# A change to a kernel

A Trainium2 kernel in Tile. Each change is traced through the code before it is run; then its result is given, and at the end why.

## The inputs

From the reference program:

~~~python
D_MODEL = 1024
BATCH = 1
SEQ = 512
DEPTH = 2
N_MIXERS = 2
N_HEADS = 4
QK_DIM = D_MODEL // (2 * N_HEADS)
V_DIM = D_MODEL // N_HEADS
CHUNK = 128
GATE_CAP = 15.0
CONV_WIDTH = 3
D_FF = 4 * D_MODEL
EPS = 1e-6
N_MLSTM_LAYERS = (DEPTH + 1) // 2
N_CONV_LAYERS = DEPTH // 2
QK_COLS = N_HEADS * QK_DIM
MLSTM_IN = 2 * QK_COLS + 2 * D_MODEL + 2 * N_HEADS
CONV_IN = 3 * D_MODEL
kernel_name = "hybrid_mlstm_shortconv_sqrelu"
_drawn_inputs = setup_inputs
def setup_inputs(seed: int = 0) -> dict:
    key = jax.random.key(seed)
    ks = jax.random.split(key, 12)
    f32 = jnp.float32
    x = jax.random.normal(ks[0], (BATCH, SEQ, D_MODEL), f32)
    norm_g = 1.0 + 0.05 * jax.random.normal(ks[1], (DEPTH, 4, D_MODEL), f32)
    w_in_mlstm = jax.random.normal(ks[2], (N_MLSTM_LAYERS, D_MODEL, MLSTM_IN), f32) * D_MODEL ** -0.5
    i_bias = -3.0 + 0.1 * jax.random.normal(ks[3], (N_MLSTM_LAYERS, N_HEADS), f32)
    f_bias = (jnp.linspace(3.0, 6.0, N_HEADS, dtype=f32)[None, :]
              + 0.1 * jax.random.normal(ks[4], (N_MLSTM_LAYERS, N_HEADS), f32))
    b_gates_mlstm = jnp.concatenate([i_bias, f_bias], axis=-1)
    g_hnorm = 1.0 + 0.05 * jax.random.normal(ks[5], (N_MLSTM_LAYERS, D_MODEL), f32)
    w_out_mlstm = jax.random.normal(ks[6], (N_MLSTM_LAYERS, D_MODEL, D_MODEL), f32) * D_MODEL ** -0.5
    w_in_conv = jax.random.normal(ks[7], (N_CONV_LAYERS, D_MODEL, CONV_IN), f32) * D_MODEL ** -0.5
    w_conv = jax.random.normal(ks[8], (N_CONV_LAYERS, CONV_WIDTH, D_MODEL), f32) * CONV_WIDTH ** -0.5
    w_out_conv = jax.random.normal(ks[9], (N_CONV_LAYERS, D_MODEL, D_MODEL), f32) * D_MODEL ** -0.5
    w_mlp_up = jax.random.normal(ks[10], (DEPTH, D_MODEL, D_FF), f32) * D_MODEL ** -0.5
    w_mlp_down = jax.random.normal(ks[11], (DEPTH, D_FF, D_MODEL), f32) * D_FF ** -0.5
    return {"x": x, "norm_g": norm_g, "w_in_mlstm": w_in_mlstm, "b_gates_mlstm": b_gates_mlstm,
            "g_hnorm": g_hnorm, "w_out_mlstm": w_out_mlstm, "w_in_conv": w_in_conv,
            "w_conv": w_conv, "w_out_conv": w_out_conv, "w_mlp_up": w_mlp_up,
            "w_mlp_down": w_mlp_down}
def setup_inputs(seed=0):
    import zlib
    import numpy as np
    out = dict(_drawn_inputs(seed))
    spreads = {}
    factors = {}
    for name, (base, spread) in spreads.items():
        noise = np.random.default_rng([zlib.crc32(name.encode()), seed]).standard_normal(out[name].shape)
        drawn = base * np.exp(spread * noise) if base else spread * noise
        out[name] = __import__('jax').numpy.asarray(drawn.astype(out[name].dtype))
    for name, factor in factors.items():
        out[name] = (out[name] * factor).astype(out[name].dtype)
    return out
~~~

## The kernel

This version passes the check below. Lines that stand in the diff are not repeated here, as marked.

~~~python
from contextlib import ExitStack
import concourse.bass as bass
import concourse.tile as tile
from concourse import mybir
from concourse.masks import make_identity
from concourse._compat import with_exitstack
F32 = mybir.dt.float32
F32R = mybir.dt.float32r
BF16 = mybir.dt.bfloat16
AF = mybir.ActivationFunctionType
ALU = mybir.AluOpType
P = 128
D = 1024
S = 512
NT = S // P
KO = D // P
H = 4
DK = 128
DV = 256
VA = DV + 1
QK = H * DK
FF = 4 * D
G = 4
# ... lines 24 to 35 stand in the diff
    tc: tile.TileContext,
    x: bass.AP,
    norm_g: bass.AP,
    w_in_mlstm: bass.AP,
    b_gates: bass.AP,
    g_hnorm: bass.AP,
    w_out_mlstm: bass.AP,
    w_in_conv: bass.AP,
    w_conv: bass.AP,
    w_out_conv: bass.AP,
    w_up: bass.AP,
    w_dn: bass.AP,
    out: bass.AP,
):
    nc = tc.nc
    x2, out2 = x[0], out[0]
# ... lines 52 to 57 stand in the diff
        return psum("pu", 4)
    def pd():
        return psum("pd", 2)
    def pt():
        return psum("pt", 2)
    def half_kb(dtype=F32, n=512):
        return big.tile([P, n], dtype, tag="t2", name="t2", bufs=NT2)
    def split(dst_hi, dst_lo, src):
        hi = nc.scalar.copy(dst_hi, src)
        lo = nc.vector.tensor_tensor(
# ... lines 68 to 92 stand in the diff
                step(BLOCK * (t1 - t0) / NT / 4)
# ... lines 94 to 100 stand in the diff
    queue = []
    def put_off(us, fn):
        queue.append([us, fn])
    def step(us):
        for item in queue:
            item[0] -= us
        while queue and queue[0][0] <= 0:
            queue.pop(0)[1]()
    def flush(n=0):
        while len(queue) > n:
            queue.pop(0)[1]()
    def proj_T_many(sources, xT, then, pb):
        n = min(pb, len(sources))
        ws = [cols_piece(*src) for src in sources[:n]]
        os = [pu() if i < 4 else pd() for i in range(n)]
        for t0, t1 in STEPS:
            flush(NT - t1)
            for i in range(n):
                proj_T(os[i], ws[i], xT, t0, t1)
                if t1 == NT:
                    then(i, os[i])
        for i in range(n, len(sources)):
            w = cols_piece(*sources[i])
            o = pu()
            proj_T(o, w, xT, 0, NT)
            then(i, o)
    ident = const.tile([P, P], F32, name="ident")
    make_identity(nc, ident)
    mhalf = const.tile([P, 2], F32, name="mhalf")
    nc.vector.memset(mhalf, -0.5)
    def gain(i, k):
        g = const.tile([P, D], F32, tag="gain", name="gain", bufs=2)
        nc.sync.dma_start(g, norm_g[i, k].partition_broadcast(P))
        return g
    def small(n=1):
        return const.tile([P, n], F32, tag="small", name="small", bufs=16)
    def rstd_of(ms, n=2):
        r = small()
        nc.vector.scalar_tensor_tensor(
            out=r, in0=ms[:, 0:1], scalar=EPS, in1=ms[:, 1:2], op0=ALU.add, op1=ALU.add
        )
        for i in range(2, n):
            nc.vector.tensor_tensor(out=r, in0=r, in1=ms[:, i : i + 1], op=ALU.add)
# ... lines 144 to 163 stand in the diff
        ms = small(2)
        for hf, hs in enumerate(halves()):
            part_ms(xt[:, hs], ms, hf)
        r = rstd_of(ms)
        xns = []
        for hs, gh in zip(halves(), g if isinstance(g, list) else [g[:, hs] for hs in halves()]):
            xn = half_kb()
            ins = nc.vector.scalar_tensor_tensor(
                out=xn, in0=xt[:, hs], scalar=r, in1=gh, op0=ALU.mult, op1=ALU.mult
            )
            xns.append(xn)
        def turn():
            for q, xn in enumerate(xns):
                tp = pt()
                for k in range(4):
# ... lines 179 to 187 stand in the diff
        put_off(late, turn)
    def add_normed(yg, ms, xt, store):
        r = rstd_of(ms, len(yg))
        for hs, y in yg:
            nc.vector.scalar_tensor_tensor(
                out=xt[:, hs], in0=y, scalar=r, in1=xt[:, hs], op0=ALU.mult, op1=ALU.add
# ... lines 194 to 203 stand in the diff
        parts = [halves() for _ in range(NT)]
        if ends:
            parts[NT - 1] = halves()[:1] + halves(4)[2:]
        ygs = [[] for _ in range(NT)]
        mss = [None] * NT
        def ks(o, t, cs, k0, k1):
            hf, c0 = divmod(cs.start, 512)
            n = cs.stop - cs.start
            for k in range(k0, k1):
# ... lines 213 to 219 stand in the diff
                )
        def done(o, t, cs):
            n = cs.stop - cs.start
            step(BLOCK * n / 512)
            i = len(ygs[t])
            if i == 0:
                mss[t] = small(len(parts[t]))
            yg = half_kb(n=n)
            ygs[t].append((cs, yg))
            last = i == len(parts[t]) - 1
            o = o[:, 0:n]
            if accs is None:
                part_ms(o, mss[t], i)
                nc.vector.tensor_tensor(out=yg, in0=o, in1=g[:, cs], op=ALU.mult)
            else:
                y = accs[t][:, cs]
                nc.vector.tensor_tensor(out=y, in0=y, in1=o, op=ALU.add)
                part_ms(y, mss[t], i)
                eng = nc.vector if ends and t == NT - 1 else nc.gpsimd
                eng.tensor_tensor(out=yg, in0=y, in1=g[:, cs], op=ALU.mult)
            if last:
                tail(t, ygs[t], mss[t])
        for hf in range(2):
            ws[hf] = [
                piece(
                    wm[r0 + 2 * i * P : r0 + 2 * (i + 1) * P, halves()[hf]].rearrange(
                        "(k p) m -> p k m", p=P
                    ),
                    2,
                )
                for i in range(4)
            ]
            os = [pd() for _ in range(2)]
            first = KO - 2 if hf == 0 else 0
            for t in range(2):
                ks(os[t], t, parts[t][hf], 0, first)
            for t in range(2):
                ks(os[t], t, parts[t][hf], first, KO)
                done(os[t], t, parts[t][hf])
        for t in range(2, NT):
            for cs in parts[t]:
                o = pd()
# ... lines 262 to 271 stand in the diff
        return wi[2 * i * P : 2 * (i + 1) * P, c0 : c0 + 512].rearrange("(k p) m -> p k m", p=P)
    def v_half(hf, ws, before, after):
        for t in range(NT):
            before(t)
            o = pu()
            for ko in range(KO):
                if ko % 2 == 0:
# ... lines 279 to 291 stand in the diff
            )
            after(t)
    grow = const.tile([1, D], F32, tag="gain", name="grow", bufs=2)
# ... lines 295 to 303 stand in the diff
    gps = [pu() for _ in range(2)]
    for hs, o in zip(halves(), gps):
        nc.tensor.matmul(o, ones, grow[:, hs], start=True, stop=True)
    normed, turn = pre_norm(0, xs[0], gps, xT, None)
    with tc.issue_after(normed):
        ws = [halved(raws[0], 2)]
    hi, lo = turn()
    def next_x(t):
        if t + 1 < NT:
            if t > 0:
                load_x(t + 1)
            pre_norm(t + 1, xs[t + 1], g0, xT, 2.6)
    with tc.issue_after(hi), tc.issue_after(lo):
        ws.append(halved(raws[1], 2))
        for hs, o in zip(halves(), gps):
            nc.scalar.copy(g0[:, hs], o)
# ... lines 320 to 326 stand in the diff
            graw,
# ... lines 328 to 334 stand in the diff
            gw[:, :, 32 * e : 32 * e + H],
            gw[:, :, 64 + 32 * e : 64 + 32 * e + H],
            graw[:, :, e * H : (e + 1) * H],
        )
    bg = const.tile([P, 1], F32, name="bg")
    nc.gpsimd.memset(bg, 0.0)
    bcol = b_gates[0].rearrange("(n one) -> n one", one=1)
    later(nc.sync.dma_start(bg[0:H, :], bcol[0:H]))
    later(nc.sync.dma_start(bg[32 : 32 + H, :], bcol[H : 2 * H]))
    bgc = const.tile([P, 1], F32, name="bgc")
    later(
        nc.vector.tensor_scalar(out=bgc, in0=bg, scalar1=1.0 / CAP, scalar2=None, op0=ALU.mult)
    )
    qT = [None] * H
    kT = [None] * H
    qk = [None] * H
    gp = pd()
    for ko in range(KO):
        for part in range(2):
# ... lines 354 to 367 stand in the diff
            nc.vector.tensor_copy(qk[h][:, 0, :], o)
            qT[h] = qk[h][:, 0, :]
    qkw = []
    def qk_blocks(i0, i1):
        for i in range(i0, i1):
            while len(qkw) < min(2 * H, i + 3):
                h, q = len(qkw) // 2, len(qkw) % 2
                qkw.append(cols_piece(wi, (0 if q else QK) + h * DK))
            o = pu()
# ... lines 377 to 388 stand in the diff
    nc.vector.tensor_tensor(out=glow, in0=gp[0:GR, :], in1=glow, op=ALU.add)
    nc.scalar.activation(th, glow, AF.Tanh, bias=bgc[0:GR], scale=1.0 / CAP)
    thi, thf = th[0:H, :], th[32:GR, :]
    e, u, lnu, nb = rows(), rows(), rows(), rows()
    nc.scalar.activation(e, thf, AF.Exp, scale=-CAP)
    nc.vector.tensor_scalar(out=u, in0=e, scalar1=1.0, scalar2=None, op0=ALU.add)
    nc.scalar.activation(lnu, u, AF.Ln)
    nc.vector.tensor_scalar(out=u, in0=u, scalar1=1.0, scalar2=None, op0=ALU.subtract)
    nc.vector.reciprocal(u, u)
    nc.vector.tensor_tensor(out=e, in0=e, in1=u, op=ALU.mult)
    nc.vector.tensor_tensor(out=lnu, in0=lnu, in1=e, op=ALU.mult)
    reset = rows()
    nc.gpsimd.memset(reset, 1.0)
    nc.gpsimd.memset(reset.rearrange("h (c l) -> h c l", l=P)[:, :, 0:1], 0.0)
    nc.vector.tensor_tensor_scan(nb, reset, lnu, 0.0, op0=ALU.mult, op1=ALU.add)
    T1 = half_kb()
    nc.gpsimd.memset(T1, 0.0)
    a = T1[0:H, :]
    nc.vector.scalar_tensor_tensor(
        out=a, in0=thi, scalar=CAP, in1=nb, op0=ALU.mult, op1=ALU.add
    )
    M = rows()
    mprev = const.tile([H, NT + 1], F32, name="mprev")
    nc.gpsimd.memset(mprev, 0.0)
    for c in range(NT):
        cs = slice(c * P, (c + 1) * P)
        nc.vector.tensor_tensor_scan(
            M[:, cs], a[:, cs], a[:, cs], mprev[:, c : c + 1], op0=ALU.max, op1=ALU.max
        )
        last = slice((c + 1) * P - 1, (c + 1) * P)
        nc.vector.tensor_tensor(
            out=mprev[:, c + 1 : c + 2], in0=M[:, last], in1=nb[:, last], op=ALU.subtract
        )
    def by_chunk(r):
        return r.rearrange("h (c l) -> h c l", l=P)
    M3 = by_chunk(M)
    nc.vector.tensor_tensor(
        out=by_chunk(T1[32 : 32 + H, :]),
        in0=mprev[:, 0:NT].unsqueeze(2).broadcast_to([H, NT, P]),
        in1=M3,
        op=ALU.subtract,
    )
    nc.vector.tensor_tensor(out=T1[64 : 64 + H, :], in0=nb, in1=M, op=ALU.subtract)
    nc.vector.tensor_tensor(
        out=by_chunk(T1[96 : 96 + H, :]),
        in0=by_chunk(a),
        in1=M3[:, :, P - 1 : P].broadcast_to([H, NT, P]),
        op=ALU.subtract,
    )
    qk_blocks(1, 4)
    cps = pt()
    for c in range(NT):
        nc.tensor.transpose(cps[:, c * P : (c + 1) * P], T1[:, c * P : (c + 1) * P], ident)
    cp4 = cps.rearrange("p (c q m) -> p c q m", c=NT, q=4)
    acol = const.tile([P, NT, H], F32, name="acol")
    nc.scalar.copy(acol, cp4[:, :, 0, 0:H])
    ecol = const.tile([P, NT, 3, H], F32, name="ecol")
    nc.scalar.activation(ecol, cp4[:, :, 1:4, 0:H], AF.Exp)
    qk_blocks(4, 5)
    lastp = half_kb(n=P)
    nc.gpsimd.tensor_copy(lastp, ident[:, P - 1 : P].to_broadcast([P, P]))
    dps = pt()
    nc.tensor.matmul(dps[:, 0 : NT * H], lastp, ecol[:, :, 0, :], start=True, stop=True)
    dec = const.tile([P, NT, H], F32, name="dec")
    nc.vector.tensor_copy(dec.rearrange("p c h -> p (c h)"), dps[:, 0 : NT * H])
    M2 = big.tile([P, S], F32R, tag="t2", name="M2", bufs=NT2)[0:GR, :]
    nc.gpsimd.memset(M2.bitcast(F32), 0.0)
    split(M2[0:H, :], M2[32:GR, :], M)
    sel = big.tile([P, H, P], F32R, tag="t2", name="sel", bufs=NT2)[0:GR, :, :]
    nc.gpsimd.memset(sel.bitcast(F32), 0.0)
    for h in range(H):
        for p0 in (0, 32):
            nc.vector.tensor_copy(
# ... lines 462 to 468 stand in the diff
        mb = pt()
        nc.tensor.matmul(mb, sel[:, h, :], M2, start=True, stop=True)
        for c in range(NT):
            nc.scalar.activation(
                DT[:, h, c, :],
                mb[:, c * P : (c + 1) * P],
                AF.Exp,
                bias=acol[:, c, h : h + 1],
                scale=-1.0,
            )
        nc.gpsimd.affine_select(
            out=DT[:, h, :, :],
            in_=DT[:, h, :, :],
            compare_op=ALU.is_ge,
            fill=0.0,
            base=0,
            pattern=[[0, NT], [1, P]],
            channel_multiplier=-1,
# ... lines 487 to 496 stand in the diff
        for h in range(H):
            nc.tensor.matmul(
# ... lines 499 to 505 stand in the diff
        )
        if c < NT - 1:
            kp = pd()
# ... lines 509 to 515 stand in the diff
            )
# ... lines 517 to 527 stand in the diff
            else:
                ep = pd()
                nc.tensor.matmul(ep[:, 0:VA], qT[h][:, cs], C[h], start=True, stop=True)
                nc.scalar.mul(comb[c][:, h, :], ep[:, 0:VA], ecol[:, c, 0, h : h + 1])
                nc.vector.tensor_tensor(
                    out=comb[c][:, h, :], in0=comb[c][:, h, :], in1=ip[:, 0:VA], op=ALU.add
                )
# ... lines 535 to 543 stand in the diff
                    nc.vector.scalar_tensor_tensor(
                        out=Cn,
                        in0=C[h],
                        scalar=dec[:, c, h : h + 1],
                        in1=vp[:, 0:VA],
                        op0=ALU.mult,
                        op1=ALU.add,
                    )
                C[h] = Cn
        hs = slice(2 * hf, 2 * hf + 2)
        r = small(2)
        den = comb[c][:, hs, DV:VA].rearrange("p h one -> p (h one)")
        nc.vector.scalar_tensor_tensor(
            out=r, in0=den, scalar=-1.0, in1=ecol[:, c, 1, hs], op0=ALU.mult, op1=ALU.max
        )
        nc.vector.tensor_tensor(out=r, in0=r, in1=den, op=ALU.max)
        nc.vector.reciprocal(r, r)
        ms = small(2)
        for i in range(2):
            nc.scalar.activation(
                junk(DV), comb[c][:, 2 * hf + i, 0:DV], AF.Square, scale=float(DV) ** -0.5,
                accum_out=ms[:, i : i + 1],
            )
        f = small(2)
        nc.vector.tensor_tensor(out=f, in0=r, in1=r, op=ALU.mult)
        nc.vector.tensor_tensor(out=f, in0=f, in1=ms, op=ALU.mult)
        nc.vector.tensor_scalar(out=f, in0=f, scalar1=EPS, scalar2=None, op0=ALU.add)
        nc.gpsimd.tensor_tensor(out=f, in0=f, in1=mhalf, op=ALU.pow)
        nc.vector.tensor_tensor(out=f, in0=f, in1=r, op=ALU.mult)
        for i in range(2):
            hh = comb[c][:, 2 * hf + i, 0:DV]
            nc.vector.tensor_scalar(
                out=hh, in0=hh, scalar1=f[:, i : i + 1], scalar2=None, op0=ALU.mult
            )
    vrow = half_kb(n=P)[0:32, :]
    nc.sync.dma_start(vrow[0:24, :], w_conv[0].rearrange("k (j p) -> (k j) p", p=P))
    nc.sync.dma_start(vrow[24:32, :], g_hnorm[0].rearrange("(j p) -> j p", p=P))
    vps = pt()
# ... lines 582 to 588 stand in the diff
        put_off(late, lambda: gated(j, sg))
    def gated(j, sg):
        h, e0 = j // 2, (j % 2) * P
        tp = pt()
        for c in range(NT):
            nc.tensor.transpose(tp[:, c * P : (c + 1) * P], comb[c][:, h, e0 : e0 + P], ident)
        pr = half_kb()
# ... lines 596 to 603 stand in the diff
            core(t - 1, 0)
    v_half(1, [piece(v_src(1, i), 2) for i in range(4)], lambda t: None, scores_and_core)
    for j in range(KO):
        w = cols_piece(wi, 2 * QK + D + j * P)
        o = pu()
        proj_T(o, w, xT, 0, NT)
# ... lines 610 to 687 stand in the diff
            us["c"] = half_kb()
            nc.scalar.copy(us["c"], o)
        elif what == 1:
            u = half_kb(n=S + 2)
            nc.gpsimd.memset(u[:, 0:2], 0.0)
            nc.vector.tensor_tensor(out=u[:, 2:], in0=o, in1=us["c"], op=ALU.mult)
            y = half_kb()
            nc.vector.tensor_scalar(
                out=y, in0=u[:, 0:S], scalar1=vcol[:, j : j + 1], scalar2=None, op0=ALU.mult
            )
            for k in range(1, 3):
                nc.vector.scalar_tensor_tensor(
                    out=y,
                    in0=u[:, k : k + S],
                    scalar=vcol[:, 8 * k + j : 8 * k + j + 1],
                    in1=y,
                    op0=ALU.mult,
                    op1=ALU.add,
                )
            us["y"] = y
# ... lines 708 to 721 stand in the diff
    "w_conv", "w_out_conv", "w_mlp_up", "w_mlp_down",
]
_OUTS = [((1, 512, 1024), "float32")]
def kernel(**inputs):
    import numpy as _np
    import concourse.bacc as _bacc
    import concourse.tile as _tile
    from concourse import mybir as _mybir
    from concourse.bass_utils import run_bass_kernel_spmd as _run
    nc = _bacc.Bacc("TRN2", target_bir_lowering=False, num_devices=1)
    arrays, args = {}, []
    for name in _INS:
        a = _np.ascontiguousarray(inputs[name])
        arrays[f"in_{name}_dram"] = a
        args.append(nc.dram_tensor(f"in_{name}_dram", a.shape, _mybir.dt.from_np(a.dtype), kind="ExternalInput").ap())
    for i, (shape, dtype) in enumerate(_OUTS):
        dt = _mybir.dt.from_np(_np.dtype(dtype))
        args.append(nc.dram_tensor(f"out_{i}_dram", shape, dt, kind="ExternalOutput").ap())
    with _tile.TileContext(nc) as tc:
        tile_hybrid_trunk(tc, *args)
    r = _run(nc, [arrays], core_ids=[0])
    got = tuple(r.results[0][f"out_{i}_dram"] for i in range(len(_OUTS)))
    return got[0]
~~~

## The check

Each version is built for the chip and then run in the instruction-level simulator with its race detector on. The run must end, and the outputs must be finite and agree with the reference within bounds. A version can fail by a data race, a semaphore race, a deadlock, NaN or inf, wrong values, a read of memory that it has not written, or a refusal by the build. The simulator fills memory that was never written with NaN and refuses most reads of bytes that still belong to an earlier tile. Tile gives a tile its slot at its first write; tiles of one tag take their slots in the order in which the code first writes them, while other ready work may be reordered; a deadlock over slots is found when the kernel is built. The race detector takes semaphore waits and drains, with what follows from them, as order. Queue order serves between TensorE's matmuls and transposes, except in the row-tile case below; on another engine it does not order a compute instruction's write after an earlier compute instruction's read, whatever the distance. It also counts as data races, when nothing orders them, two engines on one PSUM bank and 32-partition quadrant, reads included; two matmuls from different row tiles of one tiling mode into one bank and quadrant; and two Pool instructions in which different Q7 cores both read or both write the same 16 partitions, the cores being counted from each operand's start partition. A wait on an engine's compute instruction covers its earlier compute instructions. Most reads of SBUF or PSUM bytes last written under another tensor's name are refused, padding included.

## Change 1, to the kernel above

~~~diff
--- before.py
+++ after.py
@@ -24,12 +24,14 @@
 CAP = 15.0
 EPS = 1e-6
 STEPS = ((0, 2), (2, 4))
-NRAW = 2
-WSPLIT = 1
-NW = 9
+NU = 15
+NHB = 4
+NRAW = 7
 NT2 = 8
 LATE = 10.4
 BLOCK = 5.2
+PROD = 2.86
+AHEAD = 3
 @with_exitstack
 def tile_hybrid_trunk(
     ctx: ExitStack,
@@ -52,6 +54,7 @@
     const = ctx.enter_context(tc.tile_pool(name="const", bufs=1))
     big = ctx.enter_context(tc.tile_pool(name="big", bufs=1))
     ps = ctx.enter_context(tc.tile_pool(name="ps", bufs=1, space=bass.MemoryType.PSUM))
+    dram = ctx.enter_context(tc.tile_pool(name="dram", bufs=1, space=bass.MemoryType.DRAM))
     def psum(tag, bufs):
         return ps.tile([P, 512], F32, tag=tag, name=tag, bufs=bufs)
     def pu():
@@ -68,25 +71,33 @@
             out=dst_lo, in0=src, in1=dst_hi.bitcast(F32), op=ALU.subtract
         )
         return hi.ins, lo.ins
-    def load(src, a, tag="raw", bufs=NRAW):
-        raw = big.tile([P, 1024], F32, tag=tag, name="raw", bufs=bufs)
+    def unit(shape, dtype=F32):
+        return big.tile([P] + shape, dtype, tag="u", name="u", bufs=NU)
+    def pair(dtype=F32R):
+        return big.tile([P, 2, 2, 2, 256], dtype, tag="hb", name="hb", bufs=NHB)
+    def raw_tile(shape, dtype=F32):
+        return big.tile([P] + shape, dtype, tag="raw", name="raw", bufs=NRAW)
+    def load(src, a):
+        raw = raw_tile([1024])
         nc.sync.dma_start(raw.rearrange("p (a b) -> p a b", a=a), src)
         return raw
     def piece(src, a):
         return halved(load(src, a), a)
     def halved(raw, a):
-        w = big.tile([P, 2, 1024], F32R, tag="w", name="w", bufs=NW)
-        for hs in halves(WSPLIT):
-            split(w[:, 0, hs], w[:, 1, hs], raw[:, hs])
+        w = unit([2, 1024], F32R)
+        split(w[:, 0, :], w[:, 1, :], raw)
         return w.rearrange("p s (a b) -> p s a b", a=a)
     def cols_piece(wm, c0):
         return piece(wm[:, c0 : c0 + P].rearrange("(ko p) m -> p ko m", p=P), KO)
     def mm3(o, lhs, rhs, first, last):
         lh, ll = lhs
         rh, rl = rhs
-        nc.tensor.matmul(o, lh, rh, start=first, stop=False)
-        nc.tensor.matmul(o, lh, rl, start=False, stop=False)
-        nc.tensor.matmul(o, ll, rh, start=False, stop=last)
+        nc.tensor.matmul(o, lh, rh, start=first, stop=False, skip_group_check=True)
+        nc.tensor.matmul(o, lh, rl, start=False, stop=False, skip_group_check=True)
+        nc.tensor.matmul(o, ll, rh, start=False, stop=last, skip_group_check=True)
+    def rows_of(hT, k, t):
+        c = (t % 2) * P
+        return [hT[k // 2][:, i, t // 2, k % 2, c : c + P] for i in range(2)]
     def proj_T(o, w, xT, t0, t1):
         for ko in range(KO):
             if ko % 2 == 0:
@@ -94,7 +105,7 @@
             mm3(
                 o[:, t0 * P : t1 * P],
                 (w[:, 0, ko, :], w[:, 1, ko, :]),
-                (xT[0][:, t0:t1, ko, :], xT[1][:, t0:t1, ko, :]),
+                [xT.f[i][ko // 4][:, ko % 4, t0 * P : t1 * P] for i in range(2)],
                 ko == 0,
                 ko == KO - 1,
             )
@@ -144,20 +155,57 @@
         nc.gpsimd.tensor_tensor(out=r, in0=r, in1=mhalf[:, 0:1], op=ALU.pow)
         return r
     def junk(n):
-        return big.tile([P, n], BF16, tag="junk", name="junk", bufs=2)
+        return big.tile([P, n], BF16, tag="junk", name="junk", bufs=1)
     def part_ms(src, ms, i):
         n = src.shape[-1]
         nc.scalar.activation(
             junk(n), src, AF.Square, scale=float(D) ** -0.5, accum_out=ms[:, i : i + 1]
         )
-    def x_tile():
-        return big.tile([P, H * VA], F32, tag="xr", name="xr", bufs=4)
-    def acc_tile():
-        return big.tile([P, H * VA], F32, tag="acc", name="acc", bufs=4)
-    def new_xT():
-        return [
-            big.tile([P, NT, KO, P], F32R, tag=f"xT{s}", name=f"xT{s}", bufs=1) for s in range(2)
-        ]
+    class Plain:
+        def __init__(self):
+            self.f = [[unit([4, S], F32R) for _ in range(2)] for _ in range(2)]
+        def take(self, t, q, tp):
+            c = slice(t * P, (t + 1) * P)
+            return split(
+                self.f[0][q][:, :, c], self.f[1][q][:, :, c], tp.rearrange("p (k n) -> p k n", k=4)
+            )
+    class Seven:
+        def __init__(self):
+            self.f = {}
+            self.keep = [None, None]
+            self.first = None
+        def part(self, name, c, src):
+            if name not in self.f:
+                self.f[name] = unit([2, 4, 256], F32R)
+            f = self.f[name]
+            split(f[:, 0, :, c], f[:, 1, :, c], src)
+        def take(self, t, q, tp):
+            c = slice((t % 2) * P, (t % 2 + 1) * P)
+            a = tp.rearrange("p (k n) -> p k n", k=4)
+            if t < 2:
+                if t == 0:
+                    self.keep[q] = raw_tile([4, 256])
+                self.part(("a11", "a12")[q], c, a)
+                nc.scalar.copy(self.keep[q][:, :, c], a)
+                return
+            if q == 0:
+                self.first = a
+                return
+            tt = nc.vector.tensor_tensor
+            k0, k1 = (k[:, :, c] for k in self.keep)
+            def temp():
+                return half_kb().rearrange("p (k n) -> p k n", k=4)
+            s22, r3, p1 = temp(), temp(), temp()
+            nc.scalar.copy(s22, a)
+            tt(out=p1, in0=self.first, in1=s22, op=ALU.subtract)
+            tt(out=r3, in0=k0, in1=self.first, op=ALU.subtract)
+            self.part("p1", c, p1)
+            self.part("r3", c, r3)
+            tt(out=k0, in0=p1, in1=k0, op=ALU.subtract)
+            tt(out=k1, in0=k0, in1=k1, op=ALU.add)
+            self.part("p4", c, k1)
+            self.part("n2", c, k0)
+            self.part("a22", c, s22)
     def halves(n=2):
         return [slice(i * D // n, (i + 1) * D // n) for i in range(n)]
     def pre_norm(t, xt, g, xT, late):
@@ -179,9 +227,7 @@
                     nc.tensor.transpose(
                         tp[:, k * P : (k + 1) * P], xn[:, k * P : (k + 1) * P], ident
                     )
-                hi = xT[0][:, t, 4 * q : 4 * q + 4, :].rearrange("p k n -> p (k n)")
-                lo = xT[1][:, t, 4 * q : 4 * q + 4, :].rearrange("p k n -> p (k n)")
-                last = split(hi, lo, tp)
+                last = xT.take(t, q, tp)
             return last
         if late is None:
             return ins.ins, turn
@@ -194,10 +240,6 @@
             )
             if store is not None:
                 nc.sync.dma_start(store[:, hs], xt[:, hs])
-    def hb():
-        return big.tile([P, 2, S], F32R, tag="hb", name="hb", bufs=8)
-    def scratch(a, b):
-        return big.tile([P, a, b], F32, tag="w", name="scratch", bufs=NW)
     def last_product(wm, r0, hT, g, tail, accs=None, ends=False):
         flush()
         ws = {}
@@ -213,7 +255,7 @@
                 w = ws[hf][k // 2]
                 mm3(
                     o[:, 0:n],
-                    (hT[k][:, 0, t * P : (t + 1) * P], hT[k][:, 1, t * P : (t + 1) * P]),
+                    rows_of(hT, k, t),
                     (w[:, 0, k % 2, c0 : c0 + n], w[:, 1, k % 2, c0 : c0 + n]),
                     k == 0,
                     k == KO - 1,
@@ -262,10 +304,13 @@
                 ks(o, t, cs, 0, KO)
                 done(o, t, cs)
     wi = w_in_mlstm[0]
-    xT = new_xT()
-    xs = [x_tile() for _ in range(NT)]
+    xT = Plain()
+    def token_tiles():
+        ts = [unit([2, D]) for _ in range(NT // 2)]
+        return [ts[t // 2][:, t % 2, :] for t in range(NT)]
+    xs = token_tiles()
     def load_x(t):
-        nc.sync.dma_start(xs[t][:, :D], x2[t * P : (t + 1) * P, :])
+        nc.sync.dma_start(xs[t], x2[t * P : (t + 1) * P, :])
     v = [None] * NT
     def v_src(hf, i):
         c0 = 2 * QK + hf * 512
@@ -279,13 +324,15 @@
                     step(BLOCK / 4)
                 mm3(
                     o,
-                    (xT[0][:, t, ko, :], xT[1][:, t, ko, :]),
+                    [xT.f[i][ko // 4][:, ko % 4, t * P : (t + 1) * P] for i in range(2)],
                     (ws[ko // 2][:, 0, ko % 2, :], ws[ko // 2][:, 1, ko % 2, :]),
                     ko == 0,
                     ko == KO - 1,
                 )
             if hf == 0:
-                v[t] = x_tile().rearrange("p (h e) -> p h e", h=H)
+                if t % 2 == 0:
+                    v[t : t + 2] = [unit([2, H, VA])] * 2
+                v[t] = v[t][:, t % 2]
                 nc.gpsimd.memset(v[t][:, :, DV : DV + 1], 1.0)
             nc.scalar.copy(
                 v[t][:, 2 * hf : 2 * hf + 2, 0:DV], o.rearrange("p (h e) -> p h e", h=2)
@@ -295,9 +342,9 @@
     nc.sync.dma_start(grow, norm_g[0, 0].rearrange("(one n) -> one n", one=1))
     for hs in halves():
         nc.sync.dma_start(xs[0][:, hs], x2[0:P, hs])
-    raws = [load(v_src(0, i), 2, "hb", 8) for i in range(2)]
+    raws = [load(v_src(0, i), 2) for i in range(2)]
     load_x(1)
-    raws += [load(v_src(0, i), 2, "hb", 8) for i in range(2, 4)]
+    raws += [load(v_src(0, i), 2) for i in range(2, 4)]
     ones = const.tile([1, P], F32, name="ones")
     nc.vector.memset(ones, 1.0)
     g0 = const.tile([P, D], F32, tag="gain", name="gain", bufs=2)
@@ -320,7 +367,7 @@
         next_x(0)
         ws += [halved(raw, 2) for raw in raws[2:]]
     v_half(0, ws, lambda t: next_x(t) if t > 0 else None, lambda t: None)
-    graw = big.tile([P, KO, 2 * H], F32, tag="raw", name="graw", bufs=NRAW)
+    graw = raw_tile([KO, 2 * H])
     later = tc.keep_in_program_order
     later(
         nc.sync.dma_start(
@@ -328,7 +375,7 @@
             wi[:, 2 * QK + 2 * D : 2 * QK + 2 * D + 2 * H].rearrange("(ko p) m -> p ko m", p=P),
         )
     )
-    gw = big.tile([P, KO, P], F32R, tag="hb", name="gw", bufs=8)
+    gw = raw_tile([KO, P], F32R)
     nc.gpsimd.memset(gw.bitcast(F32), 0.0)
     for e in range(2):
         split(
@@ -354,14 +401,16 @@
             nc.tensor.matmul(
                 gp,
                 gw[:, ko, :],
-                xT[part][:, :, ko, :],
+                xT.f[part][ko // 4][:, ko % 4, :],
                 start=ko == 0 and part == 0,
                 stop=ko == KO - 1 and part == 1,
             )
     def take_qk(i, o):
         h = i // 2
         if i % 2 == 0:
-            qk[h] = big.tile([P, 2, S], F32, tag="hb", name="qk", bufs=8)
+            if h % 2 == 0:
+                qk[h : h + 2] = [pair(F32).rearrange("p a b c n -> p a (b c n)")] * 2
+            qk[h] = qk[h][:, h % 2, :].rearrange("p (a n) -> p a n", a=2)
             nc.scalar.mul(qk[h][:, 1, :], o, float(DK) ** -0.5)
             kT[h] = qk[h][:, 1, :]
         else:
@@ -377,12 +426,12 @@
             proj_T(o, qkw[i], xT, 0, NT)
             take_qk(i, o)
     qk_blocks(0, 1)
-    row_tiles = [acc_tile() for _ in range(4)]
+    row_tiles = [unit([4, S]) for _ in range(2)]
     row_i = [0]
     def rows():
         i = row_i[0]
         row_i[0] += 1
-        return row_tiles[i // 2][0:H, (i % 2) * S : (i % 2 + 1) * S]
+        return row_tiles[i // 4][0:H, i % 4, :]
     GR = 32 + H
     glow, th = half_kb()[0:GR, :], half_kb()[0:GR, :]
     nc.vector.tensor_copy(glow, gp[64 : 64 + GR, :])
@@ -462,7 +511,7 @@
                 sel[p0 : p0 + H, h, :],
                 ident[p0 : p0 + H, p0 + h : p0 + h + 1].to_broadcast([H, P]),
             )
-    DT = scratch(4, S).rearrange("p h (c l) -> p h c l", c=NT)
+    DT = pair(F32).rearrange("p a b c (d l) -> p (a b) (c d) l", l=P)
     for h in range(H):
         if h == 2:
             qk_blocks(5, 6)
@@ -487,10 +536,15 @@
         )
     qk_blocks(6, 8)
     comb = [None] * NT
-    Pm = scratch(NT, S)
-    kw = scratch(NT, S)
+    Pm = [None] * NT
+    kw = [None] * NT
     C = [None] * H
-    Cs = [big.tile([P, H, VA], F32, tag="hb", name="C", bufs=8) for _ in range(2)]
+    Cs = unit([2, H, VA])
+    def chunk_of(ts, c):
+        if c % 2 == 0:
+            ts[c : c + 2] = [raw_tile([2, S])] * 2
+        ts[c] = ts[c][:, c % 2, :]
+        return ts[c].rearrange("p (h l) -> p h l", h=H)
     def scores(c):
         cs = slice(c * P, (c + 1) * P)
         sp = pd()
@@ -499,7 +553,7 @@
                 sp[:, h * P : (h + 1) * P], kT[h][:, cs], qT[h][:, cs], start=True, stop=True
             )
         nc.vector.tensor_tensor(
-            out=Pm[:, c, :].rearrange("p (h l) -> p h l", h=H),
+            out=chunk_of(Pm, c),
             in0=sp.rearrange("p (h l) -> p h l", h=H),
             in1=DT[:, :, c, :],
             op=ALU.mult,
@@ -509,7 +563,7 @@
             for h in range(H):
                 nc.tensor.transpose(kp[:, h * P : (h + 1) * P], kT[h][:, cs], ident)
             nc.vector.tensor_tensor(
-                out=kw[:, c, :].rearrange("p (h l) -> p h l", h=H),
+                out=chunk_of(kw, c),
                 in0=kp.rearrange("p (h l) -> p h l", h=H),
                 in1=ecol[:, c, 2, :].unsqueeze(2).broadcast_to([P, H, P]),
                 op=ALU.mult,
@@ -517,11 +571,13 @@
     def core(c, hf):
         cs = slice(c * P, (c + 1) * P)
         if hf == 0:
-            comb[c] = acc_tile().rearrange("p (h e) -> p h e", h=H)
+            if c % 2 == 0:
+                comb[c : c + 2] = [unit([2, H, VA])] * 2
+            comb[c] = comb[c][:, c % 2]
         for h in range(2 * hf, 2 * hf + 2):
             ip = pt()
             nc.tensor.matmul(
-                ip[:, 0:VA], Pm[:, c, h * P : (h + 1) * P], v[c][:, h, :], start=True, stop=True
+                ip[:, 0:VA], Pm[c][:, h * P : (h + 1) * P], v[c][:, h, :], start=True, stop=True
             )
             if c == 0:
                 nc.scalar.copy(comb[c][:, h, :], ip[:, 0:VA])
@@ -535,9 +591,9 @@
             if c < NT - 1:
                 vp = pd()
                 nc.tensor.matmul(
-                    vp[:, 0:VA], kw[:, c, h * P : (h + 1) * P], v[c][:, h, :], start=True, stop=True
+                    vp[:, 0:VA], kw[c][:, h * P : (h + 1) * P], v[c][:, h, :], start=True, stop=True
                 )
-                Cn = Cs[c % 2][:, h, :]
+                Cn = Cs[:, c % 2, h, :]
                 if c == 0:
                     nc.vector.tensor_copy(Cn, vp[:, 0:VA])
                 else:
@@ -582,7 +638,12 @@
     nc.tensor.transpose(vps[:, 0:32], vrow, ident[0:32, 0:32])
     vcol = const.tile([P, 32], F32, name="vcol")
     nc.vector.tensor_copy(vcol, vps[:, 0:32])
-    hT = [None] * KO
+    hT = [None] * (KO // 2)
+    def put_pair(ts, j, src):
+        if j % 2 == 0:
+            ts[j // 2] = pair()
+        f = ts[j // 2]
+        split(f[:, 0, :, j % 2, :], f[:, 1, :, j % 2, :], src.rearrange("p (a n) -> p a n", a=2))
     def take_o(j, o, late):
         sg = half_kb()
         nc.scalar.activation(sg, o, AF.Sigmoid)
@@ -596,8 +657,7 @@
         nc.vector.scalar_tensor_tensor(
             out=pr, in0=tp, scalar=vcol[:, 24 + j : 25 + j], in1=sg, op0=ALU.mult, op1=ALU.mult
         )
-        hT[j] = hb()
-        split(hT[j][:, 0, :], hT[j][:, 1, :], pr)
+        put_pair(hT, j, pr)
     def scores_and_core(t):
         scores(t)
         if t > 0:
@@ -610,78 +670,168 @@
         take_o(j, o, BLOCK if j < KO - 1 else 0)
         if j <= NT:
             core((j - 1) % NT, 0 if j == 0 else 1)
-    xs = [None] * NT
-    def tail_to(gn, nxt):
+    xs = token_tiles()
+    xd = [dram.tile([P, D], F32, name=f"xd{t}") for t in range(NT)]
+    def tail_to(gn, nxt, aside=False):
         def tail(t, yg, ms2):
             if nxt is None:
                 add_normed(yg, ms2, xs[t], out2[t * P : (t + 1) * P, :])
             else:
                 add_normed(yg, ms2, xs[t], None)
                 pre_norm(t, xs[t], gn, nxt, LATE)
+                if aside:
+                    nc.sync.dma_start(xd[t], xs[t])
         return tail
     for t in range(NT):
-        xs[t] = x_tile()
-        nc.sync.dma_start(xs[t][:, :D], x2[t * P : (t + 1) * P, :])
-    xT2 = new_xT()
-    last_product(w_out_mlstm[0], 0, hT, gain(0, 1), tail_to(gain(0, 2), xT2))
+        load_x(t)
+    xT2 = Seven()
+    last_product(w_out_mlstm[0], 0, hT, gain(0, 1), tail_to(gain(0, 2), xT2, True))
+    def prod(o, fw, fx, first):
+        for p in range(4):
+            step(PROD / 4)
+            for u in range(2):
+                mm3(
+                    o[:, u * 256 : (u + 1) * 256],
+                    [fw[:, i, p, u * P : (u + 1) * P] for i in range(2)],
+                    [fx[:, i, p, :] for i in range(2)],
+                    first and p == 0 and u == 0,
+                    p == 3,
+                )
+    class Quad:
+        def __init__(self, wm, c0, c1, xT, take):
+            self.wm, self.cols, self.xT, self.take = wm, (c0, c1), xT, take
+        def block(self, kh, nh):
+            c = self.cols[nh]
+            raw = raw_tile([4, 256])
+            nc.sync.dma_start(
+                raw,
+                self.wm[kh * 512 : (kh + 1) * 512, c : c + 256].rearrange("(p q) m -> q p m", q=P),
+            )
+            return raw
+        def factor(self, src):
+            w = unit([2, 4, 256], F32R)
+            split(w[:, 0], w[:, 1], src)
+            return w
+        def values(self):
+            return raw_tile([2, 2, 256])
+        def begin(self, a=None):
+            f = self.factor(a if a is not None else self.block(0, 0))
+            self.x = pu()
+            prod(self.x, f, self.xT.f["a11"], True)
+            self.ca = self.values()
+            nc.scalar.copy(self.ca[:, 1], by_tile(self.x))
+        def first_done(self, c=None):
+            f = self.factor(c if c is not None else self.block(1, 0))
+            prod(self.x, f, self.xT.f["a12"], False)
+            self.take(0, 0, self.ca[:, 0], by_tile(self.x))
+        def run(self, begun):
+            tt = nc.vector.tensor_tensor
+            f = self.xT.f
+            a, b = self.block(0, 0), self.block(0, 1)
+            if not begun:
+                self.begin(a)
+            ca = self.ca
+            tt(out=a, in0=a, in1=b, op=ALU.add)
+            w = self.factor(a)
+            z = pu()
+            prod(z, w, f["p1"], True)
+            cb = self.values()
+            nc.scalar.copy(cb[:, 1], by_tile(z))
+            if not begun:
+                c = self.block(1, 0)
+                self.first_done(c)
+            d = self.block(1, 1)
+            tt(out=b, in0=b, in1=d, op=ALU.add)
+            w = self.factor(b)
+            y = pu()
+            prod(y, w, f["r3"], True)
+            nc.scalar.copy(cb[:, 0], by_tile(y))
+            w = self.factor(d)
+            tt(out=a, in0=a, in1=d, op=ALU.add)
+            w6 = self.factor(a)
+            prod(z, w, f["p4"], False)
+            if begun:
+                c = self.block(1, 0)
+            tt(out=a, in0=a, in1=c, op=ALU.add)
+            w4 = self.factor(a)
+            prod(y, w6, f["n2"], False)
+            tt(out=ca[:, 1], in0=by_tile(y), in1=ca[:, 1], op=ALU.add)
+            tt(out=cb[:, 0], in0=ca[:, 1], in1=cb[:, 0], op=ALU.subtract)
+            tt(out=cb[:, 0], in0=by_tile(z), in1=cb[:, 0], op=ALU.subtract)
+            tt(out=cb[:, 1], in0=cb[:, 1], in1=ca[:, 1], op=ALU.subtract)
+            o = pu()
+            prod(o, w4, f["a22"], True)
+            self.take(1, 0, cb[:, 0], None)
+            self.take(1, 1, cb[:, 1], None)
+            tt(out=ca[:, 1], in0=by_tile(o), in1=ca[:, 1], op=ALU.add)
+            self.take(0, 1, ca[:, 1], None)
+    def by_tile(o):
+        return o.rearrange("p (u n) -> p u n", u=2)
     def mlp(i, xT, gy, tail, ends=False):
-        hs = {}
-        def take(j, o):
-            r = half_kb()
-            nc.scalar.activation(r, o, AF.Relu)
-            q = half_kb()
-            nc.vector.scalar_tensor_tensor(
-                out=q, in0=o, scalar=0.0, in1=r, op0=ALU.max, op1=ALU.mult
-            )
-            hs[j] = hb()
-            split(hs[j][:, 0, :], hs[j][:, 1, :], q)
-        def up(g):
-            for j in range(g * G, (g + 1) * G):
-                w = cols_piece(w_up[i], j * P)
-                o = pu()
-                proj_T(o, w, xT, 0, NT)
-                take(j, o)
         NG = FF // P // G
-        ys = [None] * NT
+        hs = [None] * (FF // P // 2)
+        def quad(g):
+            def take(nh, half, c, o):
+                j = 2 * g + nh
+                if o is not None:
+                    nc.scalar.activation(c, o, AF.Relu)
+                else:
+                    o = c
+                nc.vector.scalar_tensor_tensor(
+                    out=c, in0=o, scalar=0.0, in1=c, op0=ALU.max, op1=ALU.mult
+                )
+                if hs[j] is None:
+                    hs[j] = pair()
+                split(hs[j][:, 0, half], hs[j][:, 1, half], c)
+            return Quad(w_up[i], g * 512, g * 512 + 256, xT, take)
+        ys = []
         def down(g):
-            ws = [
-                piece(w_dn[i][j * P : (j + 1) * P, :].rearrange("p (a m) -> p a m", a=1), 1)
-                for j in range(g * G, (g + 1) * G)
-            ]
-            for t in range(NT):
-                if g == 0:
-                    ys[t] = acc_tile()
-                for hf in range(2):
+            if g == 0:
+                ys.extend(token_tiles())
+            for hf, cs in enumerate(halves()):
+                ws = [
+                    piece(
+                        w_dn[i][r * P : (r + 2) * P, cs].rearrange("(k p) m -> p k m", p=P), 2
+                    )
+                    for r in (g * G, g * G + 2)
+                ]
+                for t in range(NT):
                     o = pd()
                     for k in range(G):
-                        hk = hs[g * G + k]
+                        w = ws[k // 2]
                         mm3(
                             o,
-                            (hk[:, 0, t * P : (t + 1) * P], hk[:, 1, t * P : (t + 1) * P]),
-                            (
-                                ws[k][:, 0, 0, hf * 512 : (hf + 1) * 512],
-                                ws[k][:, 1, 0, hf * 512 : (hf + 1) * 512],
-                            ),
+                            rows_of(hs, g * G + k, t),
+                            (w[:, 0, k % 2, :], w[:, 1, k % 2, :]),
                             k == 0,
                             k == G - 1,
                         )
-                    yh = ys[t][:, hf * 512 : (hf + 1) * 512]
+                    yh = ys[t][:, cs]
                     if g == 0:
                         nc.scalar.copy(yh, o)
                     else:
                         nc.vector.tensor_tensor(out=yh, in0=yh, in1=o, op=ALU.add)
-        proj_T_many([(w_up[i], j * P) for j in range(2 * G)], xT, take, 6)
-        down(0)
-        for g in range(1, NG - 2):
-            up(g + 1)
+        flush(2)
+        quads = [quad(g) for g in range(NG)]
+        for qd in quads[:AHEAD]:
+            qd.begin()
+        for qd in quads[:AHEAD]:
+            qd.first_done()
+        flush()
+        for g in range(2):
+            quads[g].run(True)
+        for g in range(NG - 2):
             down(g)
-        up(NG - 1)
-        last = FF // P - KO
-        last_product(w_dn[i], last * P, [hs[last + k] for k in range(KO)], gy, tail, ys, ends)
-    xT3 = new_xT()
+            quads[g + 2].run(g + 2 < AHEAD)
+            if g == NG - 4:
+                xs[:] = token_tiles()
+                for t in range(NT):
+                    nc.sync.dma_start(xs[t], xd[t])
+        last_product(w_dn[i], FF - D, hs[-(KO // 2) :], gy, tail, ys, ends)
+    xT3 = Plain()
     mlp(0, xT2, gain(0, 3), tail_to(gain(1, 0), xT3))
     us = {}
-    yT = [None] * KO
+    yT = [None] * (KO // 2)
     def take_c(i, o):
         j, what = i // 3, i % 3
         if what == 0:
@@ -708,14 +858,13 @@
         else:
             q = half_kb()
             nc.vector.tensor_tensor(out=q, in0=o, in1=us["y"], op=ALU.mult)
-            yT[j] = hb()
-            split(yT[j][:, 0, :], yT[j][:, 1, :], q)
+            put_pair(yT, j, q)
     seg = (D, 2 * D, 0)
     proj_T_many(
         [(w_in_conv[0], seg[i % 3] + (i // 3) * P) for i in range(3 * KO)], xT3, take_c, 6
     )
-    xT4 = new_xT()
-    last_product(w_out_conv[0], 0, yT, gain(1, 1), tail_to(gain(1, 2), xT4))
+    xT4 = Seven()
+    last_product(w_out_conv[0], 0, yT, gain(1, 1), tail_to(gain(1, 2), xT4, True))
     mlp(1, xT4, gain(1, 3), tail_to(None, None), ends=True)
 _INS = [
     "x", "norm_g", "w_in_mlstm", "b_gates_mlstm", "g_hnorm", "w_out_mlstm", "w_in_conv",
~~~

### Trace

1. The diff, in order.
 - Constants: `NU=15`, `NHB=4`, `NRAW=7`, `PROD`, `AHEAD=3`. A DRAM pool appears.
 - Tags `w`, `xr`, `acc`, `xT0/1` become `u`; `hb` holds pairs; `raw` also holds gate weights, `Pm`, `kw` and values; `junk` has 1 slot.
 - `mm3` gains `skip_group_check`. `rows_of` and `proj_T` get new indices.
 - `Plain` and `Seven` replace `new_xT`.
 - `qk`, `DT`, `rows`, `v`, `comb`, `Cs` and `hT` are repacked.
 - `xd` in DRAM keeps the residual during the MLP.
 - `Quad` computes the up projection with seven products; `down` takes row pairs by column half.

2. Space. The largest `u` tile is `[2, H, VA]`: 2·4·257·4 = 8224 B, a multiple of 32. 15·8224 = 123360. `hb` 4·8192 = 32768. `raw` 7·4096 = 28672. `t2` 8·2080 (2056 padded) = 16640. `junk` 1024. Const: gain 8192, ident 512, ones 512, small 16·32 = 512, ecol 192, vcol 128, acol 64, dec 64, and mhalf, bg, bgc, mprev 4·32 = 128, total 10304. The sum is 212768. The Trainium skill's SBUF page gives 224−16 = 208 KiB = 212992. It fits narrowly, as far as the printed tiles show.

3. Is the algebra right? Let X11..X22 be the token×K blocks and a, b, c, d the weight blocks. `p1`=X21−X22, `r3`=X11−X21, `n2`=p1−X11, `p4`=n2+X12.
 - x = X11a, copied to `ca[:,1]`, then +X12c: the (0,0) output.
 - y = r3(b+d)+n2(a+b+d). Adding X11a gives X21a−X22(a+b+d).
 - `cb[:,0]` = z − (that − r3(b+d)), with z = p1(a+b)+p4·d. The coefficient of b is X11, that of d is X12, that of a is 0: the (0,1) output.
 - `cb[:,1]` = p1(a+b) − that = X21b+X22d.
 - Adding X22(a+b+c+d) gives X21a+X22c.
 All four are right. The in-place updates of `a` and `b` follow any reads that need their old values.

4. PSUM flags. `first and p == 0 and u == 0` gives one start per bank. The Trainium skill's PSUM page says that start clears the whole bank's bits, so u=1 at p=0 overwrites and later passes add. That start matmul is also the tile's first write, so it takes the slot before u=1. `prod(self.x, f, ..., False)` resumes after an ACT read with its bits still set. Two-engine accesses to the bank are ordered by Tile. `pu` use: three x tiles in the begins; then z, y, o. At most 4.

5. Operands. Every DVE add takes one PSUM operand: `in0=by_tile(y), in1=ca[:, 1]`, and `p1` takes `self.first` from PSUM with `s22` copied to SBUF. GpSimd receives no new PSUM operand. F32R factors are written by `split`. For `o is None`, max(c,0)·c is the squared relu.

6. Indices. `hs[j]`, j=2g+nh, `[:, i, half, u]` matches `rows_of`: k=4g+2nh+u, so k//2=j, k%2=u, t//2=half. `put_pair` writes `f[:, 0, :, j%2, :]`, the same layout. `qk` at h=1 takes `[:, 1, :]` of the shared tile. `v` and `comb` at t=3 take index 1. `kw` for c=3 is neither written nor read. These close.

7. `hb` slots in the mixer: qk 2, DT 1, hT[0] 1. hT[1] takes DT's after `scores(3)`; hT[2] follows `core(3,0)` (j=0); hT[3] follows `core(3,1)` (j=4). No cycle.

8. `u` slots in `last_product` before `Seven`: xs 2, ws 8, a11 and a12 2: 12. Does the turn for t=2 add five while ws are live? It is put off 10.4 at `done(2)`; steps of 5.2 fire it at the start of the last `done` for t=3, after every matmul reading ws. Live then is 2+7. Before `Plain` (after MLP 0): turn(0) fires at the start of `done` for t=2, first half. Live: xs 2, ws 8, ys 1, because the unit of t=0,1 had its last read in `done` of t=1; plus 4 gives 15 of 15. It fits exactly. Mixer peak: xT 4, v 2, Cs 1, comb 2, ws 4 = 13. Conv: 4+2+6 = 12.

9. `hb` in the MLP. `first_done` for three quads writes hs[0], hs[2], hs[4]; run(0) writes hs[1]; run(1) writes hs[3], a fifth tile, before `down(0)` in the code. Is that a cycle? hs[3]'s first write waits for hs[0] or hs[1], whose last readers are in `down(0)`. Those matmuls read only hs[0] and hs[1]. Its pieces use `raw` and `u`, behind run(1)'s factors, none of which reads hs[3]. The stuck takes hold one `cb` raw tile and no PSUM. Queued with ca of quad 2, at least 4 raw slots stay free. So `down(0)` is ready work and may go ahead; its end frees two slots, for hs[3] and hs[5]. No true cycle exists, but this closing rests on the reordering the scheduler allows. Later trips hold exactly 4.

10. `raw` in run(0): ca 3, a, b, cb, d = 7 of 7; c comes after b and d have had their last reads. In the begins: keep 2, ca 3, a block 1 = 6. A run not begun holds a, b, ca, cb, c, d = 6. Fits.

11. `t2` at turn(2): xns 2, one yg, temps 3 = 6 of 8. `pt`: `self.first` and the second transpose use both slots, and no third is taken before their reads.

12. Turn(3) of `Seven` may fire inside the begins, which read only a11, complete from t<2. `flush()` precedes run(0), so p1, r3, p4, n2, a22 have all columns. `keep` is written at t=0,1 and read in the same column ranges at t=2,3.

13. DRAM: `xd[t]` is written from the finished `xs[t]` and read back at g=4. Each has its own name; Tile tracks the tile, so the load waits for the store's semaphore. `xs[:] =` alters the list that `tail` reads. `junk` with one slot only serialises ACT.

14. Weighing: algebra, flags and indices hold. The remaining risks include the fifth `hb` tile of step 9, closed by `down(0)` reading only hs[0] and hs[1], and the tight fits (SBUF space; 15 of 15 units; 7 of 7 `raw` slots). The riskiest new access is the first write of hs[3]. The forecast is a pass, with a slot deadlock as the likeliest alternative.

Verdict before the run: it passes the check (chance of passing: 77 in 100).

### Result

The version passed the check. It also gave the right result on a Trainium2 chip.

## Why change 1 passed

A near version deadlocked:

~~~text
DeadlockException: Deadlock detected!
Tile gain_5968 (needed by I-5969, InstDMACopy from kernel.py::144) is waiting for a slot of tag 'gain' (without tag= or offset=, a tile's tag is its name) of pool 'const' (bufs=2); all of that tag's slots are held by gain_1904, gain_1906.
Tile raw_2171 (needed by I-2172, InstDMACopy from kernel.py::706) is waiting for a slot of tag 'raw' (without tag= or offset=, a tile's tag is its name) of pool 'big' (bufs=7); all of that tag's slots are held by raw_1938, raw_1970, raw_2002, raw_2134, raw_2136, raw_2167, raw_2169.
If the tiles on a line above must be live at the same time, raise bufs= for their tag or give some of them another tag.
[cut]
~~~

From that version to this one:

~~~diff
--- before.py
+++ after.py
@@ -738,7 +738,8 @@
             cb = self.values()
             nc.scalar.copy(cb[:, 1], by_tile(z))
-            c, d = self.block(1, 0), self.block(1, 1)
             if not begun:
+                c = self.block(1, 0)
                 self.first_done(c)
+            d = self.block(1, 1)
             tt(out=b, in0=b, in1=d, op=ALU.add)
             w = self.factor(b)
@@ -750,4 +751,6 @@
             w6 = self.factor(a)
             prod(z, w, f["p4"], False)
+            if begun:
+                c = self.block(1, 0)
             tt(out=a, in0=a, in1=c, op=ALU.add)
             w4 = self.factor(a)
~~~

The spot that the two versions differ in is the `raw` ring in `run(True)` for the first quad. `NRAW = 7`, and the three `begin` calls leave three `ca` tiles, each needed until the end of its own run. `a`, `b` and `cb` make six, and `d` makes seven.

Here, in `run(True)`, `c` is loaded only under `if begun:`, after `w = self.factor(b)` and after `tt(out=a, in0=a, in1=d, op=ALU.add)`. By then `b` and `d` have had their last reads, so `c` finds a slot. A quad that is not begun holds `ca`, `a`, `b`, `cb`, `c`, `d`: six.

The near version loaded `c` and `d` together. Its message says raw_2171 waits while seven tiles hold the tag; they are likely the three `ca` (raw_1938, raw_1970, raw_2002), `a` and `b` (raw_2134, raw_2136), `cb` (raw_2167) and `c` (raw_2169), with `d` waiting. `b` is released only after the add that reads `d`, and `c` only after an add that follows it, so the cycle is closed. The later 'gain' wait is likely a consequence.

The deciding rule, that a tile waits for a slot of its tag, comes from the check's text and the message. The seven-product algebra and the start flags also hold in the printed code.

The trace in hindsight. Step 10 decided it: it counted seven of seven `raw` slots in the first run and placed `c` after the last reads of `b` and `d`, which is exactly what the near version lacked. Step 14 ranked the `hb` tile of step 9 as riskier; the near run shows the `raw` ring was at least as tight.

Step 5 is false: "Every DVE add takes one PSUM operand". `tt(out=a, in0=a, in1=b, op=ALU.add)` takes none; the adds take at most one.

Step 12 misplaces turn(3) of `Seven`. The three begins step only 3 · 2.86 = 8.58 of its 10.4, so it fires in the first `first_done`, which reads `a12`; that factor is also complete from t<2, so the conclusion stands.

Step 9 rested on a guess that `down(0)` may go ahead of the waiting `hs[3]`; the build settles it. The pass also settles that the tiles fit, though not the margin itself.

To carry over. When a change starts several products before finishing the first, count for each tag the tiles carried over plus those of the first run at each load, and check that every load beyond the ring follows the last read of a tile it can replace, or that this read is ready work that does not wait for the load.
